# A change to a kernel

A Trainium2 kernel in raw Bass. Each change is traced through the code before it is run; then its result is given, and at the end why.

## The inputs

From the reference program:

~~~python
D_MODEL = 1024
BATCH = 1
SEQ = 256
DEPTH = 2
N_MIXERS = 2
N_MLSTM_LAYERS = (DEPTH + N_MIXERS - 1) // N_MIXERS
N_ATTN_LAYERS = DEPTH // N_MIXERS
MLSTM_HEADS = 4
MLSTM_QK_DIM = D_MODEL // (2 * MLSTM_HEADS)
MLSTM_V_DIM = D_MODEL // MLSTM_HEADS
MLSTM_CHUNK = 128
MLSTM_N_GATES = 4 * MLSTM_HEADS
MLSTM_IN_WIDTH = 2 * MLSTM_HEADS * MLSTM_QK_DIM + 2 * D_MODEL + MLSTM_N_GATES
FGATE_BIAS_LO = 3.0
FGATE_BIAS_HI = 6.0
ATTN_HEAD_DIM = 64
ATTN_Q_HEADS = D_MODEL // ATTN_HEAD_DIM
ATTN_KV_HEADS = 4
ATTN_GROUP = ATTN_Q_HEADS // ATTN_KV_HEADS
WINDOW = 128
ATTN_BLOCK = 128
ATTN_IN_WIDTH = (ATTN_Q_HEADS + 2 * ATTN_KV_HEADS) * ATTN_HEAD_DIM
ROPE_THETA = 10000.0
D_FF = -(-(8 * D_MODEL) // (3 * 256)) * 256
EPS = 1e-6
DEPTH_2 = 1
N_META = 16
BLOCK_Q = 128
RMS_EPS = 1e-6
MLA_HEADS = 16
MLA_Q_RANK = 256
MLA_KV_RANK = 128
MLA_NOPE_DIM = 64
MLA_ROPE_DIM = 32
MLA_V_DIM = 64
MLA_WIDTH = MLA_HEADS * MLA_V_DIM
FOX_HEADS = 16
FOX_HEAD_DIM = 64
def setup_inputs(seed=0):
    out = dict(first_inputs(seed))
    for name, value in second_inputs(seed + 1).items():
        if name != "x":
            out[name + "_2"] = value
    return out
def setup_inputs(seed=0):
    import zlib
    import numpy as np
    out = dict(_drawn_inputs(seed))
    spreads = {}
    factors = {'mlstm_norm_w': 3.129, 'attn_sink': 40.634, 'norm_ffn_w': 3.12}
    for name, (base, spread) in spreads.items():
        noise = np.random.default_rng([zlib.crc32(name.encode()), seed]).standard_normal(out[name].shape)
        drawn = base * np.exp(spread * noise) if base else spread * noise
        out[name] = __import__('jax').numpy.asarray(drawn.astype(out[name].dtype))
    for name, factor in factors.items():
        out[name] = (out[name] * factor).astype(out[name].dtype)
    return out
~~~

## The kernel

This version passes the check below. Parts that the changes do not touch are left out, as marked.

~~~python
from contextlib import ExitStack
import numpy as np
import concourse.bass as bass
from concourse import mybir
from concourse.alu_op_type import AluOpType as ALU
F32 = mybir.dt.float32
F32R = mybir.dt.float32r
I32 = mybir.dt.int32
ACT = mybir.ActivationFunctionType
AX = mybir.AxisListType.X
P = 128
R = 2
S = P * R
M = 16
L = M + S
D = 1024
KT = D // P
CH = 512
EPS = 1e-6
# ... lines 20 to 22 left out
HD = 64
# ... lines 24 to 27 left out
C_FFN = (8, 24)
C_AKV, C_AQ, C_AOUT = 19, 20, 22
C_C0, C_FK, C_FQ, C_FV, C_ZM, C_GA, C_BRM, C_ZF, C_GB, C_BRF, C_OUT = 35, 36, 38, 40, 42, 43, 46, 48, 49, 52, 54
N_CHUNKS = 56
STRIDE = {"zm": 2, "ga": 2, "zf": 3, "gb": 1}
U_GATES, U_DOWN, U_K, U_V, U_Q = 0, (1, 23), 45, 46, 47
# ... lines 34 to 45 left out
KC0, Q_RANK = 464, 256
FK_EARLY = 4
# ... lines 48 to 52 left out
RIDERS = [[("fk", b), ("fk", b + 1)] for b in range(FK_EARLY, 8, 2)]
# ... lines 54 to 60 left out
TAIL_KEYS = [("brf", c, r) for c in range(2) for r in range(R)]
GROUP = 8
SPREADS = {1: ("um", 0), 2: ("um", 1), 7: ("fm", 0), 10: ("fm", 1)}
GROUP_ENDS = {GROUP: 0, 2 * GROUP: 1, 3 * GROUP: 2, 2 * NH - 1: 3}
FOX_PAIRS = range(NH - 1, 2 * NH - 1, 2)
def acc_plan():
    keys = [("mq", i) for i in range(2)]
    keys += [(n, c, r) for n in ("mv", "mo", "mout") for c in range(2) for r in range(R)]
    keys += [("ffn0", f, r) for f in range(FB) for r in range(R)]
# ... lines 70 to 76 stand in the diff
    for n in range(2 * NH):
        keys += RIDERS[n]
    keys += TAIL_KEYS + [("out", c, r) for c in range(2) for r in range(R)]
    assert len(set(keys)) == len(keys)
    return {k: n for n, k in enumerate(keys)}
USE = acc_plan()
OUT_PARTS = ((0, slice(0, D)), (1, slice(0, CH)), (1, slice(CH, D)))
A_HALVES = {0: (C_AOUT, 0), 4: (C_AOUT, 1), 7: (C_AOUT + 1, 0)}
ST_TILES = {"m_out": 8, "f0": 8, "x1": 8, "a_out": 8, "f1": 8, "u": 8, "cqkv": 3, "o_mla": 8, "o_fox": 8, "mixed": 8}
LAST = {("fk", 3): C_FK, ("fk", 7): C_FK + 1, ("fq", 3): C_FQ, ("fq", 7): C_FQ + 1}
# ... lines 87 to 93 left out
HALVES = {0: [(C_FK + 2, 0), (C_FK + 2, 1)]}
for _n, _keys in enumerate(RIDERS):
    if LAST.get(_keys[-1], N_CHUNKS) + 2 < N_CHUNKS and _n + 1 < 2 * NH:
# ... lines 97 to 99 left out
        HALVES.setdefault(_at + (_c != C_FK + 3), []).append((_c, 1))
# ... lines 101 to 109 left out
RMS = {n: i for i, n in enumerate(("x0", "hs01", "hs23", "f0", "meta", "x1", "f1", "fin", "u", "cqkv", "post0", "post1"))}
def two_blocks(nc, w_main, w_side, params, rows, c_l0, c_l1, c_b2, ident_d, x_d, x_t, meta_d, pos_d, out_d):
    ctx = ExitStack()
    with ctx:
        def sb(name, shape, dt=F32):
            return ctx.enter_context(nc.sbuf_tensor(name, shape, dt))
        def sem(name):
            return ctx.enter_context(nc.semaphore(name))
        bank = [ctx.enter_context(nc.psum_tensor(f"bank{i}", [P, 512], F32)) for i in range(8)]
        acc, tp = bank[0:2], bank[2:4]
# ... lines 120 to 123 left out
        w_hi = sb("w_hi", [P, 2, KT, CH], F32R)
        w_lo = sb("w_lo", [P, 2, KT, CH], F32R)
        s_raw = sb("s_raw", [P, 2, D])
        s_hi = sb("s_hi", [P, 2, D], F32R)
        s_lo = sb("s_lo", [P, 2, D], F32R)
        h = sb("h", [P, R, D])
# ... lines 130 to 135 left out
        stat = sb("stat", [P, 32])
        small = sb("small", [P, 42])
        ffn_nat = sb("ffn_nat", [P, 2, R, 256])
        arena = sb("arena", [P, 17232])
# ... lines 140 to 156 left out
        XN = ar(4224, R, D)
        xt = ar(0, KT, S)
        mqT, mkT, m_kn = ar(0, H0, S), ar(1024, H0, S), ar(2048, R, H0, DK)
        v_aug, o_gate = ar(6272, R, H0, VW), ar(8336, R, D)
# ... lines 161 to 176 left out
        cosT, sinT, a_o = ar(14720, S), ar(14976, S), ar(6272, R, D)
# ... lines 178 to 182 left out
        fkT, fqT, f_v, f_vm = ar(0, 8, L), ar(2176, 8, S), s_raw[:, :, :], ar(6272, D)
        kT, v_m, v_mm = ar(7296, NH, L), ar(11648, R, D), ar(13696, D)
        o_fox, y_mix = ar(7296, R, D), ar(9344, R, D)
# ... lines 186 to 188 left out
        meta_v = [v_mm[:, 0:CH], v_mm[:, CH:D], f_vm[:, 0:CH], f_vm[:, CH:D]]
        root_p = stat[:, 8:24].rearrange("p (r a) -> p r a", r=R)
        b2c, b2k = ar(16704, L + S), ar(15232, L + P)
        c_mask, q_tab, k_tab, k_sum = b2c[:, 0:L], b2c[:, L:], b2k[:, 0:L], b2k[:, L:]
        cn, cqn = ar(11648, 3, KC0), ar(11648 + 3 * KC0, 3, 384)
# ... lines 194 to 197 left out
        c0_rest = ffn_nat[:, :, :, :].rearrange("p a r n -> p (a r n)")[0:M, 784:784 + KC0 - Q_RANK]
        hm, um, m_tmp = ar(11904, D), ar(12928, D), ar(3328, KT, M)
        sq = ar(9840, D)
        gain_u, scale_u, half_u, fin_u = pcol("norm_mix0", 0, KT), small[:, 32:34], small[:, 34:36], small[:, 36:38]
# ... lines 202 to 209 left out
        row_g = ar(6272, D)
        x_landed, w_first = [sem("x_landed0"), sem("x_landed1")], sem("w_first")
        q_hi_ok, q_lo_ok, r0_ok, r0_ps, gates_ps, mk_ps, mk_ok = (
            sem(n) for n in ("q_hi_ok", "q_lo_ok", "r0_ok", "r0_ps", "gates_ps", "mk_ps", "mk_ok"))
        par_landed, xt_landed = sem("par_landed"), [sem("xt_landed0"), sem("xt_landed1")]
        xt_hi, xt_lo = sem("xt_hi"), sem("xt_lo")
        w_landed = [sem("w_landed0"), sem("w_landed1")]
        w_hi_ok, w_lo_ok = sem("w_hi_ok"), sem("w_lo_ok")
        s_landed = [sem("s_landed0"), sem("s_landed1")]
        s_hi_ok, s_lo_ok, s_used = sem("s_hi_ok"), sem("s_lo_ok"), sem("s_used")
        acc_ready = [sem("acc_ready0"), sem("acc_ready1")]
        acc_free = [sem("acc_free0"), sem("acc_free1")]
        tp_ready, st_hi_ok, st_lo_ok = sem("tp_ready"), sem("st_hi_ok"), sem("st_lo_ok")
# ... lines 223 to 230 stand in the diff
        in_landed, meta_landed, c0_landed, c1_landed, c2_landed = (
            sem("in_landed"), sem("meta_landed"), sem("c0_landed"), sem("c1_landed"), sem("c2_landed"))
        pos_landed, rowg_landed = sem("pos_landed"), [sem("rowg_landed0"), sem("rowg_landed1")]
        silu_ok, g_tp, g_hi_ok, g_lo_ok = sem("silu_ok"), sem("g_tp"), sem("g_hi_ok"), sem("g_lo_ok")
        one_ok = sem("one_ok")
        out_landed = sem("out_landed")
        def landed(i):
            return 16 * (i + 1)
        block = ctx.enter_context(nc.Block())
        gr_ok, fa_ok, fe_ok, rows_ok, hl_ok, mc_ps, mc_ok = (sem(n) for n in ("gr_ok", "fa_ok", "fe_ok", "rows_ok", "hl_ok", "mc_ps", "mc_ok"))
        kn_ps, kn_ok, bc_ps, t_ok, in_ps, ei_ok = (sem(n) for n in ("kn_ps", "kn_ok", "bc_ps", "t_ok", "in_ps", "ei_ok"))
        s0_ps, wt_ok, sd_ok, kw_ok, c_ps, c_ok, qi_ok = (sem(n) for n in ("s0_ps", "wt_ok", "sd_ok", "kw_ok", "c_ps", "c_ok", "qi_ok"))
        n_ps, rd_ok, hf_ok, n_done, hs_ok, va_ok = (sem(n) for n in ("n_ps", "rd_ok", "hf_ok", "n_done", "hs_ok", "va_ok"))
        og1_ok = sem("og1_ok")
        n_bank = (bank[6], bank[7], bank[4], bank[6])
        c_bank = (bank[5], bank[7])
        ang_ok, tab_ok, rot_ok, es_in, es_ok = (sem(n) for n in ("ang_ok", "tab_ok", "rot_ok", "es_in", "es_ok"))
        sc_ps, nm_ok, p_ok, pt_ps, pt_ok, ptm_ok, o_ps, o_ok = (
            sem(n) for n in ("sc_ps", "nm_ok", "p_ok", "pt_ps", "pt_ok", "ptm_ok", "o_ps", "o_ok"))
        k_ok, cum_ok = sem("k_ok"), sem("cum_ok")
        f_ps, f1_ok, f2_ok, ncum_ok, kpe_ps, kp_ok, kr_ps = (
            sem(n) for n in ("f_ps", "f1_ok", "f2_ok", "ncum_ok", "kpe_ps", "kp_ok", "kr_ps"))
        th_ok, z_ok, meta_part, xm_ok = sem("th_ok"), sem("z_ok"), sem("meta_part"), sem("xm_ok")
        vm_ok, uk_ps, uk_act, uk_dve = sem("vm_ok"), sem("uk_ps"), sem("uk_act"), sem("uk_dve")
        mp_ok, og_ps, og_ok, rep_ok, vu_ok = sem("mp_ok"), sem("og_ps"), sem("og_ok"), sem("rep_ok"), sem("vu_ok")
        uq_ps, uq_ok = sem("uq_ps"), sem("uq_ok")
        sp_ps, sp_ok, mt_ps, mt_ok = sem("sp_ps"), sem("sp_ok"), sem("mt_ps"), sem("mt_ok")
# ... lines 258 to 260 left out
        def _(sp):
# ... lines 262 to 264 left out
            def main(c):
                for g in range(2):
                    sp.wait_ge(w_lo_ok, 2 * c - 1 + g)
# ... lines 268 to 273 left out
            first = w_raw[:, 0, :, :].rearrange("p k n -> p (k n)")
            sp.dma_start(first[:, 0:2 * CH], w_main[0, 0][:, 0:2 * CH]).then_inc(w_first, 16)
            sp.dma_start(xt[:, 2:KT, :].rearrange("p k t -> p (k t)"), x_t[:, 2 * S:]).then_inc(xt_landed[1], 16)
            sp.dma_start(first[:, 2 * CH:], w_main[0, 0][:, 2 * CH:]).then_inc(w_landed[0], 16)
# ... lines 278 to 288 left out
            def ffn(layer):
                c0, u0 = C_FFN[layer] + 2, U_DOWN[layer] + 2
                with sp.Fori(0, FB - 1) as i:
                    main(c0 + i)
# ... lines 293 to 313 left out
        def _(pool):
            pool.memset(stat[:, :], 1.0).then_inc(one_ok, 1)
# ... lines 316 to 325 left out
            for hh in range(H0):
# ... lines 327 to 337 left out
                if hh == H0 - 1:
                    pool.wait_ge(w_hi_ok, 2 * (C_MO + 2) + 2)
                    pool.wait_ge(w_lo_ok, 2 * (C_MO + 2) + 1)
                    pool.tensor_tensor(w_lo[:, 0, 4:8, :], w_raw[:, 1, :, :], w_hi[:, 0, 4:8, :], ALU.subtract).then_inc(w_lo_ok, 1)
                n = USE[("mo", hh // 2, hh % 2)]
                pool.wait_ge(acc_free[n % 2], n // 2 + 1)
                og = o_gate[:, hh % 2, hh // 2 * CH:(hh // 2 + 1) * CH]
                pool.tensor_scalar(og, og, 1.0, None, ALU.add).then_inc(og1_ok, 1)
            pool.wait_ge(h_ready, 1)
# ... lines 347 to 349 left out
            pool.wait_ge(h_ready, 3)
            pool.dma_start(b2c, c_b2[:, 0:L + S]).then_inc(c2_landed, 16)
            pool.dma_start(b2k, c_b2[:, L + S:]).then_inc(c2_landed, 16)
            pool.dma_start(row_g, rows[0]).then_inc(rowg_landed[0], 16)
            pool.wait_ge(og_ok, 4)
            pool.dma_start(row_g, rows[1]).then_inc(rowg_landed[1], 16)
        @block.tensor
        def _(pe):
# ... lines 358 to 361 left out
            def acc_wait(key):
                n = USE[key]
                if n >= 2:
                    pe.wait_ge(acc_free[n % 2], n // 2)
                return acc[n % 2]
            def done(ins, key):
                ins.then_inc(acc_ready[USE[key] % 2], 1)
            def tok_cols(t):
                return slice(0, P) if t == 2 else slice(M + t * P, M + (t + 1) * P)
            def part_a(c, key, t, k0, k1, sh=x_hi, sl=x_lo, n0=0, n1=CH, moved=0):
                bank_ = acc_wait(key) if k0 == 0 else acc[USE[key] % 2]
                cols = tok_cols(t)
                if moved:
                    cols = slice(cols.start - moved, cols.stop - moved)
                for k in range(k0, k1):
                    if k % 4 == 0:
                        pe.wait_ge(w_lo_ok, 2 * c + k // 4 + 1)
                    ins = mm3(bank_[:, 0:n1 - n0], sh[:, k, cols], sl[:, k, cols],
                              w_hi[:, c % 2, k, n0:n1], w_lo[:, c % 2, k, n0:n1], k == 0, k == KT - 1)
                if k1 == KT:
                    done(ins, key)
            def part_meta(c, key, k0, k1):
                bank_ = acc_wait(key) if k0 == 0 else acc[USE[key] % 2]
                for k in range(k0, k1):
                    if k % 4 == 0:
                        pe.wait_ge(w_lo_ok, 2 * c + k // 4 + 1)
                    both = meta_hi[:, k, :] if k < META_G else meta_lo[:, k - META_G, :]
# ... lines 389 to 392 left out
            def part_b(c, key, b, t0, k0=0, k1=KT):
                bank_ = acc_wait(key) if k0 == 0 else acc[USE[key] % 2]
                for k in range(k0, k1):
                    if k % 4 == 0:
                        pe.wait_ge(w_lo_ok, 2 * c + k // 4 + 1)
# ... lines 398 to 401 left out
            def evacuated(*keys):
                for key in keys:
                    pe.wait_ge(acc_free[USE[key] % 2], USE[key] // 2 + 1)
# ... lines 405 to 417 left out
            def streamed(name, src, ready, products, meta=None, ahead=True):
                def turn_(k):
                    if k in ready:
                        ready[k]()
                    to_stationary(name, src, None, 0, meta, ks=(k,))
                if ahead:
                    turn_(0)
                    turn_(1)
                for k in range(ST_TILES[name]):
                    st_wait(name, k)
                    if k + 2 < ST_TILES[name]:
                        turn_(k + 2)
                    for product in products:
                        product(k)
# ... lines 432 to 435 left out
            def residual_rows(r, k):
# ... lines 437 to 441 left out
            def halves_tile(c, key, b0, k, to=None):
                bank_ = to
                if to is None:
                    bank_ = acc_wait(key) if k == 0 else acc[USE[key] % 2]
                if c == 0:
                    pe.wait_ge(q_lo_ok, k + 1)
                elif k % 4 == 0:
                    pe.wait_ge(w_lo_ok, 2 * c + k // 4 + 1)
# ... lines 450 to 570 left out
            def ffn(layer, mixer, next_st):
                name, c0, u0 = f"ffn{layer}", C_FFN[layer], U_DOWN[layer]
                n0 = USE[(name, 0, 0)]
                def up(f, j, transposes):
                    slot = (c0 + j) % 2
                    for r in range(R):
                        b_ = (n0 + r) % 2
                        pe.wait_ge(acc_free[b_], (n0 + r) // 2 + f)
                        for k in range(KT):
                            if r == 0 and k % 4 == 0:
                                pe.wait_ge(w_lo_ok, 2 * (c0 + f) + k // 4 + 1)
# ... lines 582 to 587 left out
                def turn(f):
                    for r in range(R):
                        pe.wait_ge(acc_free[(n0 + r) % 2], (n0 + r) // 2 + f + 1)
# ... lines 591 to 623 left out
                def first(k, r):
                    if k % 4 == 0:
                        pe.wait_ge(w_lo_ok, 2 * c0 + k // 4 + 1)
# ... lines 627 to 631 left out
                pe.wait_ge(acc_free[n0 % 2], n0 // 2)
                for k in range(KT - 2):
# ... lines 634 to 637 left out
                    for r in range(R):
                        if (k, r) == (0, 1):
                            pe.wait_ge(acc_free[(n0 + 1) % 2], (n0 + 1) // 2)
# ... lines 641 to 662 left out
            def a_value_tiles(k):
                bank_ = acc_wait(("av",)) if k == 0 else acc[USE[("av",)] % 2]
                if k % 4 == 0:
                    pe.wait_ge(w_lo_ok, 2 * C_AKV + k // 4 + 1)
# ... lines 667 to 674 left out
            streamed("x1", residual_rows, {4: lambda: pe.wait_ge(h_ready, 2)},
# ... lines 676 to 722 left out
            def a_out_tiles(k):
                st_wait("a_out", k)
                for r in range(R):
                    part_a(C_AOUT, ("aout", 0, r), r, k, k + 1, sh=y_hi, sl=y_lo, moved=M)
# ... lines 727 to 750 left out
            a_out_turn(KT - 2)
            a_out_turn(KT - 1)
            pe.wait_ge(um_ok, 1)
            for k in range(KT):
                ins = pe.transpose(bank[6][:, k * M:(k + 1) * M], um[0:M, k * P:(k + 1) * P], ident[0:M, 0:M])
            ins.then_inc(um_ps, 1)
            a_out_tiles(KT - 2)
            a_out_tiles(KT - 1)
            mixer_rest("aout", C_AOUT, "f1", y_hi, y_lo)
# ... lines 760 to 778 stand in the diff
            ins.then_inc(ru_ps, 1)
            part_b(C_FK, ("fk", 0), 0, 0)
            evacuated(("c0", 1), ("c0", 2))
            pe.wait_ge(c2_landed, 32)
            for t, a, n in ((0, 0, M), (1, M, P), (2, M + P, P)):
                ins = pe.transpose(bank[4][0:NH, a:a + n], cn[0:n, t, 448:464], ident[0:n, 0:n])
            ins.then_inc(f_ps, 1)
            for t, a, n in ((0, 0, M), (1, M, P), (2, M + P, P)):
                ins = pe.transpose(bank[5][0:64, a:a + n], cn[0:n, t, 384:448], ident[0:n, 0:n])
            ins.then_inc(kpe_ps, 1)
            part_b(C_FK, ("fk", 1), 1, 0)
            pe.wait_ge(kp_ok, 1)
            pe.matmul(bank[6][:, 0:L], k_sum[0:64, :], kp[0:64, :], start=True, stop=True).then_inc(kr_ps, 1)
            part_b(C_FK, ("fk", 2), 2, 0)
            def cqkv_turn(*ks):
                to_stationary("cqkv", lambda r, k: cqn[:, 1 + r, k * P:(k + 1) * P], xn_ready, 4,
                              meta=(lambda k: cqn[0:M, 0, k * P:(k + 1) * P]) if ks == (2,) else None, ks=ks)
            cqkv_turn(0, 1)
            part_b(C_FK, ("fk", 3), 3, 0, 0, KT // 2)
            cqkv_turn(2)
            part_b(C_FK, ("fk", 3), 3, 0, KT // 2, KT)
            st_wait("cqkv")
            for p in range(8):
                if p % 4 < 2:
                    b = acc_wait(("uk", p))
# ... lines 804 to 813 left out
                if p % 4 < 2:
                    done(ins, ("uk", p))
                else:
                    ins.then_inc(uk_ps, 1)
            for i, t in enumerate((2, 0, 1)):
                for cc in range(2):
                    b = acc_wait(("uv", i, cc))
                    pe.wait_ge(s_lo_ok, U_V + 1)
                    sl = U_V % 2
                    done(mm3(b[:, :], cst_h[:, 2, tok_cols(t)], cst_l[:, 2, tok_cols(t)],
                             s_hi[:, sl, cc * CH:(cc + 1) * CH], s_lo[:, sl, cc * CH:(cc + 1) * CH], True, True),
                         ("uv", i, cc))
            def mla_query(n):
                if n < 3:
                    b = acc_wait(("uq", n))
# ... lines 829 to 840 left out
                if n < 3:
                    done(ins, ("uq", n))
# ... lines 843 to 871 left out
            def values(n, v):
                pe.wait_ge(pt_ok, A2 + n + 1)
                first = n % GROUP == 0
                if first and n:
                    pe.wait_ge(og_ok, n // GROUP)
                at = slice(n % GROUP * HD, (n % GROUP + 1) * HD)
# ... lines 878 to 905 left out
            def rider(key, half):
# ... lines 907 to 914 left out
                if kind == "fv" and key[2] == 0:
                    pe.wait_ge(xm_ok, 2)
# ... lines 917 to 1018 left out
        def _(act):
            def split_main(c, slot):
                for g in range(2):
                    act.wait_ge(w_landed[g], 16 * c + 16)
                    act.activation(w_hi[:, slot, 4 * g:4 * g + 4, :], w_raw[:, g, :, :], ACT.Copy).then_inc(w_hi_ok, 1)
            def split_side(u, after=None):
                act.wait_ge(s_landed[u % 2], 16 * (u // 2 + 1))
                if after is not None:
                    act.wait_ge(acc_ready[USE[after] % 2], USE[after] // 2 + 1)
                act.activation(s_hi[:, u % 2, :], s_raw[:, u % 2, :], ACT.Copy).then_inc(s_hi_ok, 1)
            def acc_in(key):
                n = USE[key]
                act.wait_ge(acc_ready[n % 2], n // 2 + 1)
                return acc[n % 2]
            def freed(ins, key):
                ins.then_inc(acc_free[USE[key] % 2], 1)
# ... lines 1035 to 1039 left out
            def meta_in(out, rest, key, width):
                b = acc_in(key)
                act.activation(rest[0:M, 0:width], b[2 * M:3 * M, 0:width], ACT.Copy)
                act.activation(out, b[0:M, 0:width], ACT.Copy).then_inc(acc_free[USE[key] % 2], 1)
                act.drain().then_inc(meta_part, 1)
            def split_st(name, hi, scale=None, a=M, ks=None, after=None):
                for k in range(ST_TILES[name]) if ks is None else ks:
# ... lines 1047 to 1051 left out
                    act.activation(hi(k), tp_bank(n)[:, a:L], ACT.Copy, scale=sc).then_inc(st_hi_ok, 1)
            def sums(name, src, after, value, scratch=XN):
# ... lines 1054 to 1056 left out
                ins.then_inc(ss_ok, 1)
# ... lines 1058 to 1067 left out
            def split_half(c, slot, g):
                act.wait_ge(w_landed[g], 16 * c + 16)
                act.activation(w_hi[:, slot, 4 * g:4 * g + 4, :], w_raw[:, g, :, :], ACT.Copy).then_inc(w_hi_ok, 1)
# ... lines 1071 to 1073 left out
            for k in range(KT):
                if k in (0, 2):
                    act.wait_ge(xt_landed[k // 2], 16)
                act.activation(x_hi[:, k, M:L], xt[:, k, :], ACT.Copy, scale=pcol("norm_mix0", k)).then_inc(xt_hi, 1)
# ... lines 1078 to 1081 left out
                act.activation(w_hi[:, 0, k, :], w_raw[:, k // 4, k % 4, :], ACT.Copy).then_inc(q_hi_ok, 1)
                if k % 4 == 3:
                    act.drain().then_inc(w_hi_ok, 1)
                if k in (5, 6):
# ... lines 1086 to 1088 left out
                    if r:
                        ins.then_inc(ss_ok, 1)
# ... lines 1091 to 1106 left out
            for c in range(2):
                for r in range(R):
                    if c == 0:
                        carry(v_aug[:, r, 0:2, 0:DV], ("mv", c, r), scale=stat[:, 24 + r:25 + r])
                        act.wait_ge(kn_ps, r + 1)
                        act.activation(m_kn[:, r, :, :], bank[4][:, :].rearrange("p (a b) -> p a b", a=H0), ACT.Copy).then_inc(kn_ok, 1)
                    else:
                        key = ("mv", c, r)
                        act.activation(v_aug[:, r, 2 * c:2 * c + 2, 0:DV], acc_in(key)[:, :], ACT.Copy,
                                       scale=stat[:, 24 + r:25 + r]).then_inc(acc_free[USE[key] % 2], 1)
# ... lines 1117 to 1119 left out
            def squares(hh):
# ... lines 1121 to 1124 left out
                if hh % 2:
                    ins.then_inc(ss_ok, 1)
# ... lines 1127 to 1132 left out
            for hh in range(H0):
# ... lines 1134 to 1146 left out
                for d in range(2):
                    act.wait_ge(c_ps, 2 * hh + d + 1)
                    act.activation(m_c[:, d, :], c_bank[d][:, 0:VW], ACT.Copy).then_inc(c_ok, 1)
# ... lines 1150 to 1162 left out
            def mixer_out(name, c, ffn_st, gain):
# ... lines 1164 to 1177 left out
                act.wait_ge(h_ready, 1 if ffn_st == "f0" else 3)
                square(0)
                tile(3)
                square(1).then_inc(ss_ok, 1)
# ... lines 1182 to 1189 left out
            def meta_pairs():
# ... lines 1191 to 1193 left out
                act.drain().then_inc(xm_ok, 1)
            def ffn(layer, after):
                c0, u0, n0 = C_FFN[layer], U_DOWN[layer], USE[(f"ffn{layer}", 0, 0)]
                def gate(f):
                    for r in range(R):
                        act.wait_ge(acc_ready[(n0 + r) % 2], (n0 + r) // 2 + f + 1)
                        act.activation(ffn_nat[:, 0, r, :], acc[(n0 + r) % 2][:, 0:256], ACT.Silu,
                                       scale=stat[:, 24 + r:25 + r]).then_inc(silu_ok, 1)
                def turned(f, hi=ffh):
                    act.wait_ge(g_tp, FB * layer + f + 1)
                    act.activation(hi, bank[2][:, :].rearrange("p (k t) -> p k t", k=2), ACT.Copy).then_inc(g_hi_ok, 1)
                def block_(f, j, last=False, first=False):
# ... lines 1206 to 1210 left out
                    for s in range(2):
# ... lines 1212 to 1219 left out
                        act.activation(hi, side_raw(slot, last and s), ACT.Copy).then_inc(s_hi_ok, 1)
# ... lines 1221 to 1227 left out
                if layer == 0:
                    act.wait_ge(meta_landed, 16)
                    act.activation(um[0:M, :], hm[0:M, :], ACT.Square, accum_out=stat[0:M, 0:1]).then_inc(ss_ok, 1)
                else:
                    act.wait_ge(um_lo, 1)
# ... lines 1233 to 1243 left out
                for g in range(2):
                    split_half(c0 + FB + 1, c0 % 2, g)
# ... lines 1246 to 1251 left out
            def x1():
                split_st("x1", x_tile(x_hi), lambda k: pcol("norm_mix1", k))
                sums("x1", h, h_ready, 2)
                carry(ar(2560, R * S), ("av",))
            ffn(0, x1)
            acc_in(("ak",))
# ... lines 1258 to 1279 left out
            for n in range(NH):
# ... lines 1281 to 1283 left out
                act.activation(a_pt[:, n % 2, :, :], bank[5][:, :].rearrange("p (a b) -> p a b", a=4), ACT.Copy).then_inc(pt_ok, 1)
# ... lines 1285 to 1294 left out
            act.wait_ge(um_g, 1)
            act.activation(x_hi[:, :, 0:M], m_tmp, ACT.Copy).then_inc(um_hi, 1)
            mixer_out("aout", C_AOUT, "f1", "norm_ffn1")
            def u_():
                def square(row, col):
                    act.drain()
                    return act.activation(sq, row, ACT.Square, accum_out=stat[:, col:col + 1])
                gains = lambda k: gain_u[:, k:k + 1]
                split_st("u", x_tile(x_hi), gains, ks=range(4))
                act.wait_ge(h_ready, 4)
                square(h[:, 0, :], 0)
                split_st("u", x_tile(x_hi), gains, ks=(4,))
                square(h[:, 1, :], 1).then_inc(ss_ok, 1)
                split_st("u", x_tile(x_hi), gains, ks=(5,))
                next_sides(1, (0,))
                split_st("u", x_tile(x_hi), gains, ks=(6,))
                act.wait_ge(hg_ok, R)
# ... lines 1312 to 1327 stand in the diff
            act.wait_ge(c0_ok, 1)
            act.activation(cqn[0:M, 0, 256:384], cn[0:M, 0, 256:384], ACT.Square, accum_out=stat[0:M, 3:4]).then_inc(ss_ok, 1)
            act.activation(stat[:, 31:32], stat[:, 31:32], ACT.Exp, scale=0.0)
            split_main(C_FK + 1, (C_FK + 1) % 2)
            act.wait_ge(kr_ps, 1)
            for a in range(0, NH, 4):
                act.activation(kT[64:P, a:a + 4, :], bank[6][64:P, 0:L].rearrange("p (a l) -> p a l", a=1)
                               .to_broadcast([64, 4, L]), ACT.Copy)
            split_st("cqkv", x_tile(cst_h), lambda k: pcol("q_norm", k), ks=(0, 1))
            split_st("cqkv", x_tile(cst_h, 0), lambda k: pcol("q_norm", k), a=0, ks=(2,))
            for p in range(0, 8, 2):
                if p % 4 < 2:
                    b = acc_in(("uk", p))
# ... lines 1341 to 1343 left out
                act.activation(kT[0:64, 2 * p, :], b[0:64, 0:L], ACT.Copy)
                ins = act.activation(kT[0:64, 2 * p + 1, :], b[64:P, 0:L], ACT.Copy)
# ... lines 1346 to 1350 left out
            for i, t in enumerate((2, 0, 1)):
                for cc in range(2):
                    if (i, cc) == (1, 1):
                        act.drain().then_inc(vu_ok, 2)
                    if t == 2:
                        act.wait_ge(tp_ready, ST["cqkv"] + ST_TILES["cqkv"])
                        carry(v_mm[0:M, cc * CH:(cc + 1) * CH], ("uv", i, cc), rows=M)
# ... lines 1358 to 1369 left out
            def gate_in(key):
                b = acc_in(key)
                if key in ZN:
# ... lines 1373 to 1375 left out
                    act.activation(z_t[:, i % 2, :], b[:, :], ACT.Tanh,
                                   scale=half_u[:, key[2]:key[2] + 1]).then_inc(th_ok, 1)
# ... lines 1378 to 1381 left out
                freed(act.activation(out[:, key[2], key[1] * CH:(key[1] + 1) * CH], b[:, :], ACT.Tanh,
                                     scale=half_u[:, key[2]:key[2] + 1]), key)
# ... lines 1384 to 1386 left out
            def rider(key):
                kind = key[0]
                if kind in ("fk", "fq"):
                    if key in LAST:
                        acc_in(key)
# ... lines 1392 to 1408 left out
            def meta_turned(g):
                act.wait_ge(mt_ps, g + 1)
                act.activation(pt[:, 384:640], bank[2][:, 0:2 * P], ACT.Copy).then_inc(mt_ok, 1)
            def head_exps(n):
# ... lines 1413 to 1418 left out
                at = slice(n % GROUP * M, (n % GROUP + 1) * M)
                act.activation(meta_p[n // GROUP][:, :, at], kept, ACT.Copy).then_inc(mp_ok, 1)
# ... lines 1421 to 1453 left out
            acc_in(TAIL_KEYS[-1])
            split_both("mixed", lambda k: 0.5, C_OUT + 1, (C_OUT + 1) % 2, first=2)
            for c in range(2):
                for r in range(R):
# ... lines 1458 to 1460 left out
                    ins = act.activation(out_sq, acc_in(("out", c, r))[:, :] if c else o_fox[:, r, 0:CH], ACT.Square,
                                         accum_out=stat[:, 2 + 2 * r + c:3 + 2 * r + c])
                    if c == 1:
                        ins.then_inc(ss_ok, 1)
        @block.vector
        def _(dve):
            def rest_main(c, slot):
                for g in range(2):
                    dve.wait_ge(w_hi_ok, 2 * c + g + 1)
                    dve.tensor_tensor(w_lo[:, slot, 4 * g:4 * g + 4, :], w_raw[:, g, :, :],
                                      w_hi[:, slot, 4 * g:4 * g + 4, :], ALU.subtract).then_inc(w_lo_ok, 1)
# ... lines 1472 to 1477 left out
            def acc_in(key):
                n = USE[key]
                dve.wait_ge(acc_ready[n % 2], n // 2 + 1)
                return acc[n % 2]
            def rest_st(name, hi, lo, scale=None, a=M, ks=None):
                for k in range(ST_TILES[name]) if ks is None else ks:
                    n = ST[name] + k
                    dve.wait_ge(st_hi_ok, n + 1)
                    src = tp_bank(n)[:, a:L]
                    if scale is None:
                        ins = dve.tensor_tensor(lo(k), src, hi(k), ALU.subtract)
                    else:
# ... lines 1490 to 1502 stand in the diff
                dve.tensor_scalar(x, x, -0.5, None, ALU.mult)
                for step in range(3):
                    yield
                    dve.drain()
                    dve.tensor_tensor(t, y, y, ALU.mult)
                    dve.drain()
                    dve.tensor_tensor(t, t, x, ALU.mult)
                    dve.drain()
# ... lines 1511 to 1518 stand in the diff
            def x_tile(t, a=M):
                return lambda k: t[:, k, a:L]
            def rest_second(c, slot):
                dve.wait_ge(w_hi_ok, 2 * c + 2)
                dve.tensor_tensor(w_lo[:, slot, 4:8, :], w_raw[:, 1, :, :], w_hi[:, slot, 4:8, :], ALU.subtract).then_inc(w_lo_ok, 1)
            def rest_both(name, scale, c, slot, first=0, second=True, hi=None, lo=None):
                for k in range(first, KT):
                    rest_st(name, hi or x_tile(x_hi), lo or x_tile(x_lo), scale, ks=(k,))
                    if k >= 4:
                        dve.wait_ge(w_hi_ok, 2 * c + 1)
                        ins = dve.tensor_tensor(w_lo[:, slot, k - 4, :], w_raw[:, 0, k - 4, :], w_hi[:, slot, k - 4, :], ALU.subtract)
                        if k == KT - 1:
                            ins.then_inc(w_lo_ok, 1)
# ... lines 1532 to 1537 left out
            def rest_half(c, slot, g):
                dve.wait_ge(w_hi_ok, 2 * c + g + 1)
                dve.tensor_tensor(w_lo[:, slot, 4 * g:4 * g + 4, :], w_raw[:, g, :, :],
                                  w_hi[:, slot, 4 * g:4 * g + 4, :], ALU.subtract).then_inc(w_lo_ok, 1)
            dve.wait_ge(par_landed, 16)
            for k in range(KT):
# ... lines 1544 to 1547 left out
                dve.tensor_tensor(w_lo[:, 0, k, :], w_raw[:, k // 4, k % 4, :], w_hi[:, 0, k, :], ALU.subtract).then_inc(q_lo_ok, 1)
                if k % 4 == 3:
                    dve.drain().then_inc(w_lo_ok, 1)
            dve.wait_ge(in_landed, 16)
            rest_side(0)
            rest_half(1, 1, 0)
            rstd("x0", [(R, D)])
            dve.tensor_scalar(half_0, stat[:, 24:26], 0.5, None, ALU.mult)
# ... lines 1556 to 1563 left out
            rest_half(1, 1, 1)
            for i in range(2):
                n = USE[("mq", i)]
                scaled_pair(mqT[:, 2 * i:2 * i + 2, :], acc_in(("mq", i)), DK ** -0.5, acc_free[n % 2])
# ... lines 1568 to 1571 left out
            dve.tensor_tensor(gr, gr, par[0:H0, PC["b_gate"]:PC["b_gate"] + 4].rearrange("p (a b) -> p a b", b=1)
                              .to_broadcast([H0, 4, S]), ALU.add)
# ... lines 1574 to 1647 left out
            for hh in range(H0):
# ... lines 1649 to 1671 left out
                for r in range(R):
                    for d in range(2):
# ... lines 1674 to 1685 left out
                        else:
# ... lines 1687 to 1692 left out
                            dve.scalar_tensor_tensor(out=xs, in0=b[:, 0:DV], scalar=small[:, 3:4], in1=xs,
                                                     op0=ALU.mult, op1=ALU.add).then_inc(n_done, 1)
# ... lines 1695 to 1702 left out
            dve.wait_ge(w_lo_ok, 2 * (C_MO + 2) + 2)
            rest_both("m_out", lambda k: pcol("mlstm_norm", k), C_MO + 3, 1, first=4, **m2_tiles)
            def mixer_out(name, ch, ffn_st, gain):
                for c in range(2):
                    for r in range(R):
# ... lines 1708 to 1712 left out
                        dve.tensor_tensor(hs, hs, b[:, :], ALU.add).then_inc(acc_free[USE[key] % 2], 1)
                        if (c, r) == (1, 1):
                            dve.drain().then_inc(h_ready, 1)
# ... lines 1716 to 1733 left out
                ins.then_inc(w_lo_ok, 1)
# ... lines 1735 to 1760 left out
            def meta_rows():
                rstd("meta", [(1, D)], rows=M, out=28)
                dve.tensor_scalar(um[0:M, :], hm[0:M, :], stat[0:M, 28:29], None, ALU.mult).then_inc(um_ok, 1)
            def ffn(layer, first_tiles, after):
                c0, u0, n0 = C_FFN[layer], U_DOWN[layer], USE[(f"ffn{layer}", 0, 0)]
                def product(f, between=None):
                    for r in range(R):
# ... lines 1768 to 1771 left out
                        dve.scalar_tensor_tensor(out=ffn_nat[:, 1, r, :], in0=acc[b_][:, 256:512], scalar=root_col(r),
                                                 in1=ffn_nat[:, 0, r, :], op0=ALU.mult, op1=ALU.mult).then_inc(acc_free[b_], 1)
# ... lines 1774 to 1804 left out
                for cc in range(2):
# ... lines 1806 to 1809 left out
                    ins.then_inc(h_ready if cc else h_half, 1)
# ... lines 1811 to 1817 left out
            def rotated(key, out):
                b = acc_in(key)
                both = b[:, :].rearrange("p (e s) -> p e s", e=2)
                dve.drain()
                dve.tensor_tensor(a_cos, both, cos2, ALU.mult)
                dve.tensor_tensor(a_sin, both, sin2, ALU.mult).then_inc(acc_free[USE[key] % 2], 1)
# ... lines 1824 to 1829 left out
            def x1():
# ... lines 1831 to 1843 left out
                dve.wait_ge(acc_free[n % 2], n // 2 + 1)
# ... lines 1845 to 1872 left out
            def group_masked(j):
                st_ = a_st[:, j % 2, :, :]
                for g in range(NG):
# ... lines 1876 to 1879 left out
                    for r in range(R):
                        dve.tensor_tensor_reduce(a_sm[j % 2][:, g, r, :], as_bank[g][:, r * S:(r + 1) * S], a_mask[:, r, :], HD ** -0.5,
                                                 float(np.finfo(np.float32).min), ALU.add, ALU.max,
# ... lines 1883 to 1887 left out
                dve.tensor_tensor(st_[:, 3, :].rearrange("p (r g) -> p r g", r=R), st_[:, 1, :].rearrange("p (r g) -> p r g", r=R),
                                  sinks, ALU.add).then_inc(es_in, 1)
            def group_attended(j):
# ... lines 1891 to 1893 left out
                dve.tensor_tensor(st_[:, 2, :], st_[:, 2, :], st_[:, 3, :], ALU.add)
# ... lines 1895 to 1904 left out
            for j in range(NG):
# ... lines 1906 to 1909 left out
                if j < 2:
                    rest_half(C_AOUT, C_AOUT % 2, j)
                    rotated(("aq", 2 + j), aqT[:, 2 + j, :, :])
            rest_st("a_out", lambda k: y_hi[:, k, :], lambda k: y_lo[:, k, :], ks=range(4))
            rest_half(C_AOUT + 1, (C_AOUT + 1) % 2, 0)
            rest_st("a_out", lambda k: y_hi[:, k, :], lambda k: y_lo[:, k, :], ks=(4, 5))
            rest_half(C_AOUT + 1, (C_AOUT + 1) % 2, 1)
            group_attended(NG - 1)
            rest_st("a_out", lambda k: y_hi[:, k, :], lambda k: y_lo[:, k, :], ks=(6, 7))
            dve.wait_ge(um_ps, 1)
            g = pcol("pre_norm", 0, KT)
            dve.tensor_tensor(m_tmp, bank[6][:, 0:KT * M].rearrange("p (k t) -> p k t", k=KT),
                              g.rearrange("p (k t) -> p k t", t=1).to_broadcast([P, KT, M]), ALU.mult).then_inc(um_g, 1)
            dve.tensor_tensor(gain_u, g, pcol("norm_final", 0, KT), ALU.mult)
            dve.wait_ge(um_hi, 1)
            dve.tensor_tensor(x_lo[:, :, 0:M], m_tmp, x_hi[:, :, 0:M], ALU.subtract).then_inc(um_lo, 1)
            mixer_out("aout", C_AOUT, "f1", "norm_ffn1")
            def u_tiles(ks):
                rest_st("u", x_tile(x_hi), x_tile(x_lo), lambda k: gain_u[:, k:k + 1], ks=ks)
            def u_():
                u_tiles((2, 3))
                dve.wait_ge(rowg_landed[0], 16)
                for r in range(R):
                    dve.tensor_tensor(XN[:, r, :], h[:, r, :], row_g, ALU.mult).then_inc(hg_ok, 1)
# ... lines 1934 to 1955 stand in the diff
            dve.wait_ge(ru_ps, 1)
            dve.tensor_copy(r_row[:, M:L], bank[6][:, 0:S])
            dve.drain()
            def keys_scaled(b):
                bk = acc_in(("fk", b))
                dve.tensor_tensor(fkT[:, b, :], bk[:, 0:L], r_row, ALU.mult).then_inc(acc_free[USE[("fk", b)] % 2], 1)
            def queries_scaled(b):
                bk = acc_in(("fq", b))
                dve.scalar_tensor_tensor(out=fqT[:, b, :], in0=bk[:, 0:S], scalar=HD ** -0.5, in1=r_row[:, M:L],
                                         op0=ALU.mult, op1=ALU.mult).then_inc(acc_free[USE[("fq", b)] % 2], 1)
# ... lines 1966 to 1969 left out
            rstd("cqkv", [(3, 256), (3, 128)])
            for i in (1, 2):
                dve.tensor_scalar(cqn[:, i, 0:256], cn[:, i, 0:256], root_col(i), None, ALU.mult)
                dve.tensor_scalar(cqn[:, i, 256:384], cn[:, i, 256:384], root_col(3 + i), None, ALU.mult)
            dve.tensor_scalar(cqn[0:M, 0, 256:384], cn[0:M, 0, 256:384], stat[0:M, 27:28], None, ALU.mult).then_inc(xn_ready, 1)
            keys_scaled(1)
            rest_half(C_FK + 1, (C_FK + 1) % 2, 0)
# ... lines 1977 to 1981 left out
            dve.tensor_scalar(fr[0], bank[4][0:NH, 0:L], par[0:NH, PC["fox_b"]:PC["fox_b"] + 1], None, ALU.add)
# ... lines 1983 to 1985 left out
            for p in range(1, 8, 2):
                if p % 4 < 2:
                    b = acc_in(("uk", p))
# ... lines 1989 to 1993 left out
                ins.then_inc(acc_free[USE[("uk", p)] % 2] if p % 4 < 2 else uk_dve, 1)
            rest_side(U_Q)
            rest_half(C_FK + 1, (C_FK + 1) % 2, 1)
            def forget_sums():
# ... lines 1998 to 2002 left out
                dve.tensor_tensor_scan(fr[2], fr[3], fr[1], 0.0, ALU.mult, ALU.add)
# ... lines 2004 to 2006 left out
            def query(n):
                if n < 3:
                    b, free = acc_in(("uq", n)), acc_free[USE[("uq", n)] % 2]
# ... lines 2010 to 2015 left out
            def gate_rows():
                dve.tensor_copy(cum_hl[0:NH, :], ncum)
                dve.tensor_tensor(cum_sel, ident[:, 0:NH], ident[:, 64:64 + NH], ALU.add)
                dve.drain()
                dve.tensor_tensor(cum_hl[64:64 + NH, :], ncum, cum_hl[0:NH, :], ALU.subtract).then_inc(cum_ok, 1)
            def gate(key):
                if key[0] == "fv" and key[2] == 0:
                    v = f_vm[0:M, key[1] * CH:(key[1] + 1) * CH]
                    dve.wait_ge(meta_part, key[1] + 1)
                    dve.tensor_tensor(v, v, fv_rest[0:M, :], ALU.add).then_inc(vm_ok, 1)
# ... lines 2026 to 2029 left out
                if key in ZN:
# ... lines 2031 to 2034 left out
                    dve.scalar_tensor_tensor(out=t, in0=t, scalar=1.0, in1=z[:, :], op0=ALU.add,
                                             op1=ALU.mult).then_inc(acc_free[USE[key] % 2], 1)
# ... lines 2037 to 2044 left out
                dve.wait_ge(acc_free[USE[gate_key] % 2], USE[gate_key] // 2 + 1)
                ins = dve.scalar_tensor_tensor(out=g, in0=g, scalar=1.0, in1=b[:, :], op0=ALU.add, op1=ALU.mult)
                ins.then_inc(acc_free[USE[key] % 2], 1)
                if key[0] == "brm":
                    dve.drain().then_inc(z_ok, 1)
                else:
                    dve.drain()
                    dve.tensor_tensor(y, y, g, ALU.add).then_inc(z_ok, 1)
# ... lines 2053 to 2165 left out
            for c in range(2):
                half = slice(c * CH, (c + 1) * CH)
                for r in range(R):
                    if c == 0:
                        n = USE[("out", c, r)]
                        dve.wait_ge(acc_free[n % 2], n // 2 + 1)
                        dve.tensor_tensor(XN[:, r, half], o_fox[:, r, half], row_g[:, half], ALU.mult)
                        continue
                    dve.wait_ge(ss_ok, RMS[f"post{r}"] + 1)
# ... lines 2175 to 2177 left out
                    for rr, part in OUT_PARTS:
                        if rr == r:
                            dve.scalar_tensor_tensor(out=XN[:, r, part], in0=XN[:, r, part], scalar=root_col(0),
                                                     in1=h[:, r, part], op0=ALU.mult, op1=ALU.add).then_inc(z_ok, 1)
def k_tiles(w):
    return w.reshape(-1, P, w.shape[1]).transpose(1, 0, 2)
def main_chunks(i):
# ... lines 2185 to 2192 left out
    parts = [*cols(i["mlstm_w_in"][0][:, 0:3072]), *cols(i["mlstm_w_out"][0])]
# ... lines 2194 to 2210 left out
    cq, ckv, kpe, zm, fq, fk, fv, fl, zf, ga, gb = seg
# ... lines 2212 to 2276 left out
def kernel(**inputs):
# ... lines 2278 to 2281 left out
    rows = np.stack([np.broadcast_to(i["norm_final_w"], (P, D)), np.broadcast_to(i["post_norm_g_2"][0], (P, D))])
# ... lines 2283 to 2295 left out
~~~

## The check

Each version is built for the chip and then run in the instruction-level simulator with its race detector on. The run must end, and the outputs must be finite and agree with the reference within bounds. A version can fail by a data race, a semaphore race, a deadlock, NaN or inf, wrong values, a read of memory that it has not written, or a refusal by the build. The simulator fills memory that was never written with NaN and refuses most reads of bytes that still belong to an earlier tile. The race detector takes semaphore waits and drains, with what follows from them, as order. Queue order serves between TensorE's matmuls and transposes, except in the row-tile case below; on another engine it does not order a compute instruction's write after an earlier compute instruction's read, whatever the distance. It also counts as data races, when nothing orders them, two engines on one PSUM bank and 32-partition quadrant, reads included; two matmuls from different row tiles of one tiling mode into one bank and quadrant; and two Pool instructions in which different Q7 cores both read or both write the same 16 partitions, the cores being counted from each operand's start partition. A wait on an engine's compute instruction covers its earlier compute instructions. Most reads of SBUF or PSUM bytes last written under another tensor's name are refused, padding included.

## Change 1, to the kernel above

~~~diff
--- before.py
+++ after.py
@@ -70,7 +70,7 @@
     keys += [("av",), ("ak",)] + [("aq", j) for j in range(NG)]
     keys += [("aout", c, r) for c in range(2) for r in range(R)]
     keys += [("ffn1", f, r) for f in range(FB) for r in range(R)]
-    keys += [("c0", t) for t in range(3)] + [("fk", b) for b in range(FK_EARLY)]
+    keys += [("c0", t) for t in (1, 2)] + [("fk", b) for b in range(FK_EARLY)]
     keys += [("uk", p) for p in range(8) if p % 4 < 2] + [("uv", t, c) for t in range(3) for c in range(2)]
     keys += [("uq", 0)]
     keys += [("uq", 1), ("uq", 2)]
@@ -223,8 +223,8 @@
         xn_ready = sem("xn_ready")
         h_ready, h_half = sem("h_ready"), sem("h_half")
         av_ok = sem("av_ok")
-        um_ok, um_ps, um_g, um_hi, um_lo, ru_ok, ru_ps, rrow_ok, c0_part, c0_ok = (
-            sem(n) for n in ("um_ok", "um_ps", "um_g", "um_hi", "um_lo", "ru_ok", "ru_ps", "rrow_ok", "c0_part", "c0_ok"))
+        um_ok, um_ps, um_g, um_hi, um_lo, ru_ok, ru_ps, rrow_ok, c0_ps, c0_part, c0_ok = (
+            sem(n) for n in ("um_ok", "um_ps", "um_g", "um_hi", "um_lo", "ru_ok", "ru_ps", "rrow_ok", "c0_ps", "c0_part", "c0_ok"))
         hg_ok = sem("hg_ok")
         rs_ok, rb_ps = sem("rs_ok"), sem("rb_ps")
         ss_ok = sem("ss_ok")
@@ -760,19 +760,13 @@
             ffn(1, "aout", "u")
             def tile_c0(i, t):
                 return lambda k: part_a(C_C0, ("c0", i), t, k, k + 1, n1=KC0)
-            def meta_c0(k):
-                bank_ = acc_wait(("c0", 0)) if k == 0 else acc[USE[("c0", 0)] % 2]
-                if k % 4 == 0:
-                    pe.wait_ge(w_lo_ok, 2 * C_C0 + k // 4 + 1)
+            streamed("u", residual_rows, {4: lambda: pe.wait_ge(h_ready, 4)}, [tile_c0(1, 0), tile_c0(2, 1)], ahead=False)
+            pe.wait_ge(xm_ok, 1)
+            for k in range(KT):
                 both = meta_hi[:, k, :] if k < META_G else meta_lo[:, k - META_G, :]
-                keys = slice(Q_RANK, KC0)
-                pe.matmul(bank_[0:3 * M, keys], both, w_hi[:, C_C0 % 2, k, keys], start=k == 0, stop=False)
-                ins = pe.matmul(bank_[0:3 * M, keys], both, w_lo[:, C_C0 % 2, k, keys], start=False, stop=k == KT - 1)
-                if k == KT - 1:
-                    done(ins, ("c0", 0))
-            pe.wait_ge(xm_ok, 1)
-            streamed("u", residual_rows, {4: lambda: pe.wait_ge(h_ready, 4)}, [meta_c0, tile_c0(1, 0)], ahead=False)
-            part_a(C_C0, ("c0", 2), 1, 0, KT, n1=KC0)
+                pe.matmul(bank[7][0:3 * M, 0:KC0 - Q_RANK], both, w_hi[:, C_C0 % 2, k, Q_RANK:KC0], start=k == 0, stop=False)
+                ins = pe.matmul(bank[7][0:3 * M, 0:KC0 - Q_RANK], both, w_lo[:, C_C0 % 2, k, Q_RANK:KC0], start=False, stop=k == KT - 1)
+            ins.then_inc(c0_ps, 1)
             pe.wait_ge(ru_ok, 1)
             for r in range(R):
                 ins = pe.transpose(bank[6][:, r * P:(r + 1) * P], scale_u[:, r:r + 1].to_broadcast([P, P]), ident[:, :])
@@ -1312,16 +1306,15 @@
                 square(XN[:, 0, :], 2)
                 split_st("u", x_tile(x_hi), gains, ks=(7,))
                 square(XN[:, 1, :], 3).then_inc(ss_ok, 1)
-                b = acc_in(("c0", 0))
-                act.activation(c0_rest, b[2 * M:3 * M, Q_RANK:KC0], ACT.Copy)
-                act.activation(cn[0:M, 0, Q_RANK:KC0], b[0:M, Q_RANK:KC0], ACT.Copy).then_inc(acc_free[USE[("c0", 0)] % 2], 1)
-                act.drain().then_inc(c0_part, 1)
                 next_sides(1, (1,))
             ffn(1, u_)
             act.wait_ge(ru_ok, 1)
             for i in (1, 2):
                 carry(cn[:, i, :], ("c0", i), KC0, scale=scale_u[:, i - 1:i])
-            act.drain()
+            act.wait_ge(c0_ps, 1)
+            act.activation(c0_rest, bank[7][2 * M:3 * M, 0:KC0 - Q_RANK], ACT.Copy)
+            act.activation(cn[0:M, 0, Q_RANK:KC0], bank[7][0:M, 0:KC0 - Q_RANK], ACT.Copy)
+            act.drain().then_inc(c0_part, 1)
             for i in (1, 2):
                 act.activation(cqn[:, i, 0:256], cn[:, i, 0:256], ACT.Square, accum_out=stat[:, i:i + 1])
                 act.activation(cqn[:, i, 256:384], cn[:, i, 256:384], ACT.Square, accum_out=stat[:, 3 + i:4 + i])
@@ -1490,13 +1483,18 @@
                         ins = dve.scalar_tensor_tensor(out=lo(k), in0=src, scalar=scale(k), in1=hi(k),
                                                        op0=ALU.mult, op1=ALU.subtract)
                     ins.then_inc(st_lo_ok, 1)
-            def rstd_steps(name, parts, rows=P, first=0, out=24):
+            def rstd_steps(name, parts, rows=P, first=0, out=24, of_normed=False):
                 i, n = RMS[name], sum(w for w, _ in parts)
                 dve.wait_ge(ss_ok, i + 1)
                 at = 0
                 for w, width in parts:
-                    dve.tensor_scalar(stat[0:rows, 8 + at:8 + at + w], stat[0:rows, first + at:first + at + w], 1.0 / width, EPS, ALU.mult, ALU.add)
+                    dve.tensor_scalar(stat[0:rows, 8 + at:8 + at + w], stat[0:rows, first + at:first + at + w], 1.0 / width,
+                                      0.0 if of_normed and at else EPS, ALU.mult, ALU.add)
                     at += w
+                if of_normed:
+                    dve.drain()
+                    dve.scalar_tensor_tensor(out=stat[0:rows, 8 + w:8 + 2 * w], in0=stat[0:rows, 8:8 + w], scalar=EPS,
+                                             in1=stat[0:rows, 8 + w:8 + 2 * w], op0=ALU.mult, op1=ALU.add)
                 x, y, t = stat[0:rows, 8:8 + n], stat[0:rows, 16:16 + n], stat[0:rows, first:first + n]
                 dve.drain()
                 dve.tensor_scalar(y.bitcast(I32), x.bitcast(I32), -0.5, float(0x5F3759DF), ALU.mult, ALU.add)
@@ -1511,8 +1509,8 @@
                     dve.scalar_tensor_tensor(out=y if step < 2 else stat[0:rows, out:out + n], in0=t, scalar=1.5, in1=y,
                                              op0=ALU.add, op1=ALU.mult)
                 dve.drain()
-            def rstd(name, parts, rows=P, first=0, out=24):
-                for _ in rstd_steps(name, parts, rows, first, out):
+            def rstd(name, parts, rows=P, first=0, out=24, of_normed=False):
+                for _ in rstd_steps(name, parts, rows, first, out, of_normed):
                     pass
             def root_col(k):
                 return stat[:, 24 + k:25 + k]
@@ -1934,22 +1932,16 @@
                     u_tiles((4 + r,))
                 next_sides(1, (0,))
                 u_tiles((6, 7))
-                rstd("fin", [(R, D)])
+                dve.wait_ge(ss_ok, RMS["fin"] + 1)
+                rstd("u", [(R, D), (R, D)], of_normed=True)
+                dve.tensor_copy(scale_u, stat[:, 26:28])
+                dve.tensor_scalar(half_u, stat[:, 26:28], 0.5, None, ALU.mult).then_inc(ru_ok, 1)
                 dve.tensor_copy(fin_u, stat[:, 24:26])
-                dve.tensor_tensor(half_u, stat[:, 24:26], stat[:, 24:26], ALU.mult)
-                dve.drain()
-                dve.wait_ge(ss_ok, RMS["u"] + 1)
-                dve.tensor_tensor(stat[:, 2:4], stat[:, 2:4], half_u, ALU.mult)
-                dve.drain()
-                rstd("u", [(R, D)], first=2)
-                dve.tensor_tensor(scale_u, fin_u, stat[:, 24:26], ALU.mult)
-                dve.drain()
-                dve.tensor_scalar(half_u, scale_u, 0.5, None, ALU.mult).then_inc(ru_ok, 1)
+                rest_half(C_FK, C_FK % 2, 1)
                 dve.memset(stat[:, 0:4:3], 1.0)
                 dve.wait_ge(c0_part, 1)
                 keys = cn[0:M, 0, Q_RANK:KC0]
                 dve.tensor_tensor(keys, keys, c0_rest, ALU.add).then_inc(c0_ok, 1)
-                rest_half(C_FK, C_FK % 2, 1)
                 next_sides(1, (1,))
             ffn(1, u_tiles, u_)
             dve.memset(r_row[:, 0:M], 1.0)
~~~

### Trace

1. Hunks in order.
- `acc_plan`: the `("c0", 0)` key goes, so every later key moves down by one and changes parity.
- A new semaphore `c0_ps`.
- PE: `meta_c0` leaves the accumulators. `streamed("u", ...)` now runs `tile_c0(1, 0)` and `tile_c0(2, 1)`. Afterwards come `xm_ok` and 16 matmuls into `bank[7][0:48, 0:208]`, with `c0_ps` on the last.
- ACT: the copies into `c0_rest` and `cn[0:M, 0, 256:464]` move from inside `u_` to after the two `carry` calls, with the drain that raises `c0_part`.
- DVE `rstd_steps`: a flag `of_normed`.
- DVE `u_`: one four-column root replaces two; `rest_half(C_FK, C_FK % 2, 1)` moves from after the `c0_ok` add to before the wait on `c0_part`.

2. Accumulator keys. c0,1 and c0,2 are consecutive, n and n+1, so they fall in different banks. Inside `streamed`, k = 0..7 runs both products, each through `acc_wait` at k = 0 and `acc[USE % 2]` later; the two open groups sit in separate banks and cannot clear each other's bits. `done` falls at k = 7 for each. Printed later code takes its bank and its semaphore from `USE`, so the parity moves with it. No printed line fixes a parity for fk, uk or uv.

3. Is bank 7 free when the new matmuls begin? Which bank the ffn down products use is left out, but DVE's closing add increments `h_ready` after the loop over `cc`, and PE waits `h_ready >= 4` in `turn_(4)`, before the loop of k on bank 7. A wait on a compute instruction covers the earlier compute ones of that engine. The reader, ACT, waits `c0_ps`. A later user of bank 7 would come after `st_wait("cqkv")` at the earliest among the left-out uk lines; ACT's cqkv splits follow its bank 7 reads. Among the printed lines, banks 4, 5 and 6 serve in between. The output of 48 rows and 208 columns is 832 bytes, one bank. `start` at k = 0 clears once, `stop` is on the last. ACT's reads at partitions 32:48 and 0:16 are within the written rows.

4. The operands. `meta_hi` and `meta_lo` are covered by `xm_ok >= 1`, which now stands after the stream; the row products use columns M onward of `x_hi`/`x_lo` through `tok_cols`, so they do not need it. `w_hi[:, 1]` and `w_lo[:, 1]` of chunk 35 are covered by the `w_lo_ok` waits inside `part_a` for k = 0 and 4, before the meta loop. C_FK is chunk 36 in slot 0, so it does not overwrite slot 1. The refill of slot 1 by chunk 37 is `split_main(C_FK + 1, ...)` on ACT, printed after ACT's `c0_ps` wait, hence after the last meta matmul.

5. Arithmetic of the new root. Columns 0:2 hold sums of h squared, columns 2:4 sums of (h g) squared, since `XN` is `h * row_g`. With `w` = 2 after the loop, x[0:2] = ms(h) + EPS and x[2:4] = ms(hg) + EPS * (ms(h) + EPS). The old product was rs(h) * rsqrt(ms(hg) * rs(h)^2 + EPS), that is 1 / sqrt(ms(hg) + EPS / rs(h)^2), and 1 / rs(h)^2 = ms(h) + EPS. The two agree. A drain stands before the `scalar_tensor_tensor` and another before the seed. n = 4 gives x in 8:12, y in 16:20, output 24:28, so `stat[:, 26:28]` is scale and 24:26 is fin. Both squares are in: `ss_ok` is waited to `RMS["u"] + 1`, the higher index. Values hold.

6. Does `ru_ok` still cover `scale_u`? `tensor_copy(scale_u, ...)` precedes the instruction with `ru_ok`, and a wait on that compute instruction covers earlier compute instructions. `fin_u` comes after, but its later readers are not shown to depend on `ru_ok`. Nothing is wrong here.

7. Deadlock: ACT's `c0_ps` wait needs PE's meta loop, which needs `xm_ok` and `h_ready`; the `c0_part` wait on DVE needs ACT past `ru_ok`, raised by DVE earlier. PE's ru transposes need `ru_ok`. No printed cycle.

8. Who reads `cn[0:M, 0, 256:464]`, and by what order? ACT reads 256:384 after `c0_ok`. PE reads the rest: `pe.transpose(bank[4][0:NH, a:a + n], cn[0:n, t, 448:464], ...)` and the same of 384:448, each with t = 0, n = 16 as first case. The writers are ACT's copy and then DVE's `tensor_tensor(keys, keys, c0_rest, ALU.add)`, which raises `c0_ok`. PE has no printed wait on `c0_ok`.

9. So what covered it before? `part_b(C_FK, ("fk", 0), 0, 0)` at k = 4 waits `w_lo_ok >= 2 * 36 + 1 + 1 = 74`. The 74th increment is `rest_half(C_FK, C_FK % 2, 1)`, which used to stand after the add on DVE, so the wait carried the add, and through `c0_part` ACT's copy, to PE. Now that `rest_half` stands before `dve.wait_ge(c0_part, 1)` and the add. The wait for 74 passes with the add still ahead.

10. Is there another path? PE's waits between `ru_ok` and the transposes, besides those on `w_lo_ok` inside `part_b`, are:
- `ru_ok`: raised before `c0_part` is waited for.
- `acc_wait(("fk", 0))`: the free of c0,1 by ACT's first carry.
- `evacuated(("c0", 1), ("c0", 2))`: frees by the two carries, both ahead of ACT's new copy into `cn[0:M, 0, ...]`.
- `c2_landed >= 32`: Pool DMAs issued after `h_ready` 3.

None follows ACT's copy or DVE's add. The four left-out lines in `part_b` sit where `part_a` has its `mm3` and `done`; what they hold is not shown, and `part_a` has no wait there.

11. Would time save it? The fk,0 products take long, and the two copies and the add are short, so the values would probably be right. The race detector takes waits and drains as order, though, and here ACT's write and DVE's write are unordered with PE's reads of the same bytes. In the old layout ACT's copy also preceded through the same chain; both edges are lost together.

12. Weighing. The root, the key plan, bank 7 and the slots close. What remains is PE's transposes of `cn[0:16, 0, 384:464]` against ACT's copy and DVE's add, the edge having gone with the moved `rest_half`. It stands on every schedule as a missing order, independent of timing. The forecast is a data race; the doubt is only a wait hidden in the omitted lines of `part_b`.

Verdict before the run: it fails with a data race (chance of passing: 10 in 100).

### Result

The version failed with a data race.

~~~text
RaceCondition: Single-core race (core 0)
READ(arena) without proper synchronization with prior op WRITE(arena) which is DVE instruction #627, but this READ is only synchronized with DVE instructions through #625.
Prior Instruction I-7815 : DVE TensorTensor wait:S[c0_part]>=1 out=[dt.float32@arena_set+11904:[[17232, 16], [1, 208]]] in=[dt.float32@arena_set+11904:[[17232, 16], [1, 208]], dt.float32@ffn_nat_set+784:[[1024, 16], [1, 208]]] op=AluOpType.add  update:S[c0_ok]++1
Current Instruction I-3321 :  PE Matmult wait:S[c2_landed]>=32 out=[dt.float32@bank4_set:[[512, 16], [1, 16]]] in=[dt.float32@ident_set:[[128, 16], [1, 16]], dt.float32@arena_set+12096:[[17232, 16], [1, 16]]] start_tensor_calc=True stop_tensor_calc=True is_transpose=True tile_size=(32, 32) tile_position=(0, 0) 
~~~

## Trying a fix

Step 9 of the trace found this fault. DVE #627 is the `keys` add at arena 11904, which raises `c0_ok`. PE's I-3321 reads arena 12096, column 448 of `cn[0:M, 0, ...]`, and is ordered only through DVE #625. PE needs `c0_ok` before both transpose groups.

~~~diff
--- before.py
+++ after.py
@@ -774,4 +774,5 @@
             part_b(C_FK, ("fk", 0), 0, 0)
             evacuated(("c0", 1), ("c0", 2))
+            pe.wait_ge(c0_ok, 1)
             pe.wait_ge(c2_landed, 32)
             for t, a, n in ((0, 0, M), (1, M, P), (2, M + P, P)):
~~~

The wait orders DVE's add before the reads of columns 448:464 and 384:448, and through `c0_part` it also carries ACT's copy. No cycle appears: the add needs `c0_part`, which needs `c0_ps`, and PE raises that earlier. The moved `rest_half` stays. Remaining risk is a second race in left-out lines, on bank 7, `stat` or `c0_rest`, which the first fault may have hidden; the printed order looks sound for them. Chance of passing: 85 in 100.

The patched version passed the check.

The run confirms that the wait on `c0_ok` closes the race and adds no deadlock; the patched version was not run on a chip. The patch cures the fault: both transpose groups read bytes that the add writes. The moved `rest_half` and the rest of the change stay. The t = 1 and t = 2 transposes read nothing that the add writes, but they stand behind t = 0 in PE's queue and so wait with it. The printed code shows no other place to mend.

## Why change 1 failed

The rule that decides the case is that a wait on a compute instruction covers that engine's earlier compute instructions, and nothing later. It comes from the statement of the check. In the passing kernel the add stood before the `rest_half` whose increment PE awaits in `part_b`, so that wait covered it.

A chip is exposed too: the Trainium skill's overview, "Trainium Architecture — The Big Picture", says engines synchronize only through semaphores. Whether wrong numbers would appear there is not known.

The trace in hindsight. The verdict before the run was right. Step 9 decided it, and steps 8 and 10 found no other printed edge. Step 10 rested on the left-out lines of `part_b`, as it said; the result settles that they hold no covering wait. Step 3's claim about later users of bank 7 and step 6's about readers of `fin_u` lean on left-out lines; the patched version keeps both arrangements and passed, so the simulator objects to neither. One detail of step 3 is false: `ins.then_inc(h_ready if cc else h_half, 1)` stands inside the loop over `cc` and raises `h_ready` in its last pass (cc = 1), not after the loop; the order drawn from it is unaffected.

To carry over. When an instruction that increments a shared semaphore moves ahead of a write on its engine, look for accesses on other engines whose only order after that write was the moved increment. Give them another order: a wait on the write's own semaphore, as here, or on the increment of a compute instruction or a drain that still follows the write on its engine.
